# A change to a kernel

A Trainium2 kernel in raw Bass. Each change is traced through the code before it is run; then its result is given, and at the end why.

## The inputs

From the reference program:

~~~python
D_MODEL = 1024
BATCH = 1
SEQ = 256
DEPTH = 2
FOX_HEADS = 8
FOX_HEAD_DIM = 64
FOX_WIDTH = FOX_HEADS * FOX_HEAD_DIM
Q_BLOCK = 128
CONV_CHANNELS = D_MODEL // 2
CONV_WIDTH = 31
MLSTM_HEADS = 8
MLSTM_HEAD_DIM = 128
MLSTM_WIDTH = MLSTM_HEADS * MLSTM_HEAD_DIM
MLSTM_CONV_WIDTH = 4
MLSTM_CHUNK = 64
D_FF = 2816
N_EXPERTS = 8
TOP_K = 2
D_FF_EXPERT = 3584
EPS = 1e-6
IN0_WIDTH = 3 * FOX_WIDTH + FOX_HEADS + 2 * CONV_CHANNELS
IN1_WIDTH = 3 * MLSTM_WIDTH + 2 * MLSTM_HEADS
kernel_name = "fox_conformer_mlstm_moe_hybrid"
_drawn_inputs = setup_inputs
def setup_inputs(seed: int = 0) -> dict:
    key = jax.random.key(seed)
    ks = iter(jax.random.split(key, 32))
    def nrm(shape, scale):
        return jax.random.normal(next(ks), shape, jnp.float32) * scale
    def gain(n):
        return 1.0 + nrm((n,), 0.02)
    D = D_MODEL
    return {
        "x": nrm((BATCH, SEQ, D), 1.0),
        "l0_norm1_g": gain(D),
        "l0_w_in": nrm((D, IN0_WIDTH), D ** -0.5),
        "l0_b_f": 2.0 + nrm((FOX_HEADS,), 0.5),
        "l0_dw_w": nrm((CONV_WIDTH, CONV_CHANNELS), CONV_WIDTH ** -0.5),
        "l0_dw_b": nrm((CONV_CHANNELS,), 0.02),
        "l0_cln_g": gain(CONV_CHANNELS),
        "l0_cln_b": nrm((CONV_CHANNELS,), 0.02),
        "l0_w_out": nrm((FOX_WIDTH + CONV_CHANNELS, D), (FOX_WIDTH + CONV_CHANNELS) ** -0.5),
        "l0_norm2_g": gain(D),
        "l0_w_gate": nrm((D, D_FF), D ** -0.5),
        "l0_w_up": nrm((D, D_FF), D ** -0.5),
        "l0_w_down": nrm((D_FF, D), D_FF ** -0.5),
        "l1_norm1_g": gain(D),
        "l1_w_in": nrm((D, IN1_WIDTH), D ** -0.5),
        "l1_b_i": nrm((MLSTM_HEADS,), 0.1),
        "l1_b_f": 3.0 + nrm((MLSTM_HEADS,), 0.5),
        "l1_conv_w": nrm((MLSTM_CONV_WIDTH, MLSTM_WIDTH), MLSTM_CONV_WIDTH ** -0.5),
        "l1_conv_b": nrm((MLSTM_WIDTH,), 0.02),
        "l1_wq_head": nrm((MLSTM_HEADS, MLSTM_HEAD_DIM, MLSTM_HEAD_DIM), MLSTM_HEAD_DIM ** -0.5),
        "l1_wk_head": nrm((MLSTM_HEADS, MLSTM_HEAD_DIM, MLSTM_HEAD_DIM), MLSTM_HEAD_DIM ** -0.5),
        "l1_hnorm_g": gain(MLSTM_WIDTH),
        "l1_w_out": nrm((MLSTM_WIDTH, D), MLSTM_WIDTH ** -0.5),
        "l1_norm2_g": gain(D),
        "l1_router": nrm((D, N_EXPERTS), D ** -0.5),
        "l1_e_gate": nrm((N_EXPERTS, D, D_FF_EXPERT), D ** -0.5),
        "l1_e_up": nrm((N_EXPERTS, D, D_FF_EXPERT), D ** -0.5),
        "l1_e_down": nrm((N_EXPERTS, D_FF_EXPERT, D), D_FF_EXPERT ** -0.5),
        "final_norm_g": gain(D),
    }
def setup_inputs(seed=0):
    import zlib
    import numpy as np
    out = dict(_drawn_inputs(seed))
    spreads = {}
    factors = {'l1_b_i': 64.0,
     'l1_hnorm_g': 2.86,
     'final_norm_g': 7.426,
     'l0_cln_b': 2.674,
     'l1_norm2_g': 6.124}
    for name, (base, spread) in spreads.items():
        noise = np.random.default_rng([zlib.crc32(name.encode()), seed]).standard_normal(out[name].shape)
        drawn = base * np.exp(spread * noise) if base else spread * noise
        out[name] = __import__('jax').numpy.asarray(drawn.astype(out[name].dtype))
    for name, factor in factors.items():
        out[name] = (out[name] * factor).astype(out[name].dtype)
    return out
~~~

## The kernel

This version passes the check below. Parts that the changes do not touch are left out, as marked.

~~~python
from contextlib import ExitStack
import concourse.bass as bass
from concourse import mybir
ALU = mybir.AluOpType
ACT = mybir.ActivationFunctionType
AX_X = mybir.AxisListType.X
F32 = mybir.dt.float32
F32R = mybir.dt.float32r
I32 = mybir.dt.int32
P = 128
# ... lines 11 to 16 stand in the diff
ARENA = 19200
COLS = 4096
def bass_hybrid_trunk(nc, x, l0_norm1_g, l0_w_in, l0_b_f, l0_dw_w, l0_dw_b, l0_cln_g, l0_cln_b, l0_w_out,
                      l0_norm2_g, l0_w_gate, l0_w_up, l0_w_down, l1_norm1_g, l1_w_in, l1_b_i, l1_b_f,
                      l1_conv_w, l1_conv_b, l1_wq_head, l1_wk_head, l1_hnorm_g, l1_w_out, l1_norm2_g,
                      l1_router, l1_e_gate, l1_e_up, l1_e_down, final_norm_g, out):
    _, T, D = x.shape
    TT = T // P
    KD = D // P
    H = l0_b_f.shape[0]
    DH = 64
# ... lines 28 to 31 left out
    TAPS1 = l1_conv_w.shape[0]
    DFF = l0_w_gate.shape[1]
    NF = DFF // P
    NE, _, DFE = l1_e_gate.shape
    GROUPS = DFE // TILE
    CPG = TILE // P
# ... lines 38 to 40 left out
    def wide(w, c0, n):
        return w[:, c0:c0 + n].rearrange("(k p) n -> p k n", p=P)
    front = []
    for c0 in (3 * FW + H, 3 * FW + H + CC, 0, FW, 2 * FW):
        front.append([(wide(l0_w_in, c0, TILE), 0, TILE)])
    for half in range(2):
        front.append([(wide(l0_w_out, half * TILE, TILE), 0, TILE)])
    PAIRS = DFF // 256
    for p in range(PAIRS):
        front.append([(wide(l0_w_gate, p * 256, 256), 0, 256), (wide(l0_w_up, p * 256, 256), KD * 256, 256)])
    DOWNS = -(-NF // 4)
# ... lines 52 to 58 stand in the diff
        front.append([(wide(l1_w_out, half * TILE, TILE), 0, TILE)])
    T_GLU, T_Q, T_K, T_V, T_OUT0, T_PAIR = 0, 2, 3, 4, 5, 7
    T_DOWN = T_PAIR + PAIRS
# ... lines 62 to 74 stand in the diff
        arena_at = nc.sbuf_base
        arena = sb("arena", [P, ARENA])
        class Phase:
            def __init__(self):
                self.at = 0
            def __call__(self, name, shape, dt=F32):
                words = 1
                for n in shape[1:]:
                    words *= n
                t = nc.alloc_sbuf_tensor_at(name, shape, dt, offset=arena_at + 4 * self.at)
                self.at += words
                assert self.at <= ARENA, name
# ... lines 87 to 92 stand in the diff
        ch_mean = layers("ch_mean", [P, P])
        mask_qk = layers("mask_qk", [P, P])
        mask_kq = layers("mask_kq", [P, P])
        neg_sel = layers("neg_sel", [H, H, P])
# ... lines 97 to 101 left out
        prm = sb("prm", [P, P])
        dww = layers("dww", [P, P])
        wf = layers("wf", [P, KD, H])
        wif = layers("wif", [P, KD, 2 * H])
        wr = sb("wr", [P, KD, NE])
        bf0 = sb("bf0", [P, H])
        bif1 = sb("bif1", [P, 2 * H])
# ... lines 109 to 115 left out
        def region(start, *dims):
            n = 1
            for d in dims:
                n *= d
            v = work[:, start:start + n]
            if len(dims) == 2:
                v = v.rearrange("p (a b) -> p a b", a=dims[0])
            if len(dims) == 3:
                v = v.rearrange("p (a b c) -> p a b c", a=dims[0], b=dims[1])
            return v
# ... lines 126 to 131 left out
        lnc = region(5240, NC4, T)
        lnsq = region(6264, NC4, T)
        catT = region(7288, KD, T)
        probs = region(9336, 2, 3 * P)
        probsT = region(10104, 2, 3 * P)
        att = region(10872, TT, FW)
# ... lines 138 to 150 stand in the diff
        wts = region(13096, 2, 3 * P)
        num = region(0, TT, H, P + 1)
# ... lines 153 to 159 stand in the diff
        x_lo = moe("x_lo", [P, KD, CAP], F32R)
        h_hi = moe("h_hi", [P, 2, TILE], F32R)
        h_lo = moe("h_lo", [P, 2, TILE], F32R)
        ye = moe("ye", [P, D])
# ... lines 164 to 170 left out
        ps = [ctx.enter_context(nc.psum_tensor(f"bank{b}", [P, 512], F32)) for b in range(8)]
        G_NORM = [0, 8, 16, 24]
        C_DWB, C_CLNG, C_CLNB, C_CB1, C_HN, C_CW1 = 32, 36, 40, 44, 52, 60
# ... lines 174 to 177 left out
        def S3(i):
            return small[:, i, :].rearrange("p (t h) -> p t h", t=TT)
        landed = [sem(f"landed{i}") for i in range(RING)]
        tiles_used = sem("tiles_used")
# ... lines 182 to 192 left out
        sq_done = sem("sq_done")
        var_ready = sem("var_ready")
        rstd_ready = sem("rstd_ready")
        xn_ready = sem("xn_ready")
# ... lines 197 to 202 stand in the diff
        logf_ready = sem("logf_ready")
        cum_ready = sem("cum_ready")
        cum_copied = sem("cum_copied")
        cumT_ready = sem("cumT_ready")
# ... lines 207 to 227 left out
        pT_copied = sem("pT_copied")
        pv_ready = sem("pv_ready")
        att_ready = sem("att_ready")
        attT_ready = sem("attT_ready")
# ... lines 232 to 240 stand in the diff
        conv1_tap = sem("conv1_tap")
        uT_ready = sem("uT_ready")
        v1_ready = sem("v1_ready")
        v1_copied = sem("v1_copied")
        o1_ready = sem("o1_ready")
        og_ready = sem("og_ready")
# ... lines 247 to 293 left out
        ye_act = sem("ye_act")
        y_done = sem("y_done")
        y_added = sem("y_added")
        moe_done = sem("moe_done")
# ... lines 298 to 304 stand in the diff
        landed_at = []
        for t, parts in enumerate(front):
            slot_count[slot(t)] += 16 * len(parts)
            landed_at.append(slot_count[slot(t)])
# ... lines 309 to 313 left out
        order.append((2, GROUPS - 1))
        def expert_tile(q, n):
            j = q * NT + n
            s = (FRONT + j) % RING
# ... lines 318 to 323 stand in the diff
            for t in range(TT):
                sp.dma_start(xres[:, t, :], x[0, t * P:(t + 1) * P, :]).then_inc(x_in, 16)
            for dst, w in ((wf, wide(l0_w_in, 3 * FW, H)), (wif, wide(l1_w_in, 3 * D, 2 * H)), (wr, wide(l1_router, 0, NE))):
                sp.dma_start(dst[:, :, :], w).then_inc(small_in, 16)
# ... lines 328 to 335 stand in the diff
                    sp.dma_start(dst, src).then_inc(landed[slot(t)], 16)
            def load_expert(pair, q, e):
# ... lines 338 to 345 stand in the diff
                    if kind < 2:
                        src = row[:, g * TILE:(g + 1) * TILE]
                    else:
                        src = row[g * TILE:(g + 1) * TILE, :]
                    k = src.shape[0] // P
                    sp.dma_start(ring[:, s, :].rearrange("p (k n) -> p k n", k=k),
                                 src.rearrange("(k p) n -> p k n", p=P)).then_inc(landed[s], 16)
# ... lines 353 to 355 left out
            sp.wait_ge(flag_ready, 1)
# ... lines 357 to 362 left out
            for t in range(TT):
                sp.wait_ge(fin_ready, t + 1)
                sp.dma_start(out[0, t * P:(t + 1) * P, :], xn[:, t, :]).then_inc(stored, 16)
            sp.wait_ge(stored, 16 * TT)
        @block.gpsimd
        def _(pool):
            pool.memset(ident[:, :], 0.0).then_inc(pool_chain, 1)
# ... lines 370 to 407 left out
        def _(act):
# ... lines 409 to 420 left out
            act.dma_start(bif1[:, 0:H], l1_b_i.partition_broadcast(P)).then_inc(small_in, 16)
            act.dma_start(bif1[:, H:2 * H], l1_b_f.partition_broadcast(P)).then_inc(small_in, 16)
            def norm_squares(i):
# ... lines 424 to 429 left out
                for t in range(TT):
                    act.activation(xn[:, t, :], xres[:, t, :], ACT.Square,
                                   accum_out=ss[:, 0, t:t + 1]).then_inc(sq_done, 1)
            def norm_gains(i):
                for b in (0, 2):
                    act.wait_ge(xT_ready, 4 * i + b + 1)
# ... lines 436 to 441 stand in the diff
                act.wait_ge(act_chain, i + 1)
                act.activation(S(l), S(e), ACT.Ln, bias=1.0).then_inc(ln_ready, 1)
            norm_squares(0)
            act.wait_ge(prm_ready, 2)
            norm_gains(0)
            log_sigmoid_part(0, 1, 2, 3)
            for c in range(NC4):
                act.wait_ge(glu_ready, c + 1)
                act.activation(glu_sg[:, c, :], ps[1 + c][:, T:2 * T], ACT.Sigmoid).then_inc(sg_ready, 1)
            for c in range(NC4):
                act.wait_ge(qk_ready, c + 1)
                b = (5, 6, 7, 0)[c]
                act.activation(qT0[:, c, :], ps[b][:, 0:T], ACT.Copy, scale=DH ** -0.5).then_inc(qk_copied, 1)
                act.activation(kT0[:, c, :], ps[b][:, T:2 * T], ACT.Copy).then_inc(qk_copied, 1)
            for t in range(TT):
                act.wait_ge(v_ready, t + 1)
                act.activation(v0[:, t, :], ps[1 + t][:, :], ACT.Copy).then_inc(v_copied, 1)
            for h in range(H):
# ... lines 460 to 463 left out
                act.activation(probs[:, h % 2, 0:P], ps[b][:, 0:P], ACT.Exp, bias=S3(5)[:, 0, h:h + 1],
                               accum_out=S3(6)[:, 0, h:h + 1]).then_inc(exp_ready, 1)
                act.activation(probs[:, h % 2, P:3 * P], ps[b][:, P:3 * P], ACT.Exp, bias=S3(5)[:, 1, h:h + 1],
                               accum_out=S3(6)[:, 1, h:h + 1]).then_inc(exp_ready, 1)
# ... lines 468 to 472 left out
            act.wait_ge(ln_scaled, 1)
            for c in range(NC4):
                act.activation(catT[:, NC4 + c, :], conv[:, c, :], ACT.Silu, scale=prm[:, C_CLNG + c:C_CLNG + c + 1],
                               bias=prm[:, C_CLNB + c:C_CLNB + c + 1]).then_inc(convT_ready, 1)
# ... lines 477 to 509 stand in the diff
                act.activation(qT1[:, h, :], ps[b][:, 0:T], ACT.Copy).then_inc(qk1_copied, 1)
                act.activation(kT1[:, h, :], ps[b][:, T:2 * T], ACT.Copy, scale=P ** -0.5).then_inc(qk1_copied, 1)
            act.wait_ge(m_ready, 1)
            act.activation(S(21), S(20), ACT.Exp, scale=-1.0).then_inc(enm_ready, 1)
            def num_copy(h):
                act.wait_ge(num_ready, h + 1)
                act.activation(num[:, :, h, :], ps[5 + h % 2][:, :].rearrange("p (t d) -> p t d", t=TT)[:, :, 0:P + 1],
                               ACT.Copy).then_inc(num_copied, 1)
            for h in range(H):
# ... lines 519 to 521 left out
                act.activation(dec[:, h % 2, 0:2 * P], ps[3 + h % 2][:, 0:2 * P], ACT.Exp,
                               bias=S3(16)[:, 0, h:h + 1]).then_inc(act_chain, 1)
                act.activation(dec[:, h % 2, 2 * P:3 * P], ps[3 + h % 2][:, 2 * P:3 * P], ACT.Exp,
                               bias=S3(16)[:, 1, h:h + 1]).then_inc(dec_ready, 1)
# ... lines 526 to 531 left out
            for b in (0, 2):
                act.wait_ge(hcT_ready, b + 1)
                for k in (2 * b, 2 * b + 1):
                    act.activation(catT1[:, k, :], ps[4 + b][:, (k % 2) * T:(k % 2 + 1) * T], ACT.Copy,
                                   scale=prm[:, C_HN + k:C_HN + k + 1]).then_inc(hcT_act, 1)
            norm_squares(3)
            act.wait_ge(xn_ready, 8)
# ... lines 539 to 542 left out
            def expert(pair, q):
                def count(sem, n, per):
                    act.wait_ge(sem, pair * (2 * per) + (q * per + n))
                def hi(u):
                    s, at = expert_tile(q, u // 2)
                    if u % 2 == 0:
                        act.wait_ge(landed[s], pair * PER_PAIR + at)
                    count(split_used, u + 1, 2 * NT)
                    act.activation(w_hi[:, u % SPLITS, :], half_tile(s, u % 2), ACT.Copy).then_inc(hi_ready, 1)
# ... lines 552 to 585 left out
        def _(dve):
            links = [0]
            def link(ins):
                links[0] += 1
                ins.then_inc(dve_chain, 1)
                dve.wait_ge(dve_chain, links[0])
            def bc(ap, n):
                return ap.unsqueeze(2).broadcast_to([ap.shape[0], ap.shape[1], n])
            def both(ap):
                return ap.unsqueeze(1).broadcast_to([ap.shape[0], TT, ap.shape[1]])
            def norm_scale(i):
                dve.wait_ge(sq_done, 2 * i + 2)
                dve.tensor_scalar(ss[:, 1, :], ss[:, 0, :], 1.0 / D, EPS, ALU.mult, ALU.add).then_inc(var_ready, 1)
# ... lines 599 to 601 left out
                for t in range(TT):
                    dve.tensor_scalar(xn[:, t, :], xres[:, t, :], ss[:, 2, t:t + 1], None, ALU.mult).then_inc(xn_ready, 1)
            def norm_gains(i):
                for b in (1, 3):
                    dve.wait_ge(xT_ready, 4 * i + b + 1)
# ... lines 607 to 612 stand in the diff
                    half, t = n // 2, n % 2
                    v = xres[:, t, half * 512:(half + 1) * 512]
                    dve.tensor_tensor(v, v, ps[banks[n]][:, :], ALU.add).then_inc(res_added, 1)
            def neg_abs(i, z, az):
                dve.scalar_tensor_tensor(out=S(az), in0=S(z), scalar=-1.0, in1=S(z), op0=ALU.mult,
                                         op1=ALU.min).then_inc(absz_ready, 1)
            def log_f(i, z, l, lf):
                dve.wait_ge(ln_ready, i + 1)
                dve.scalar_tensor_tensor(out=S(lf), in0=S(z), scalar=0.0, in1=S(l), op0=ALU.min,
                                         op1=ALU.subtract).then_inc(logf_ready, 1)
            dve.wait_ge(prm_T, 1)
            dve.tensor_copy(prm[:, 0:N_ROWS1], ps[7][:, 0:N_ROWS1]).then_inc(prm_ready, 1)
# ... lines 625 to 629 left out
            dve.wait_ge(gate_pre, 1)
# ... lines 631 to 633 left out
            def glu(c):
# ... lines 635 to 637 left out
                dve.tensor_tensor(upad[:, c, PAD0:PAD0 + T], ps[1 + c][:, 0:T], glu_sg[:, c, :], ALU.mult).then_inc(u_ready, 1)
            glu(0)
            dve.wait_ge(cum_ready, 1)
            dve.tensor_copy(S(7), ps[0][:, 16:16 + TT * H]).then_inc(cum_copied, 1)
# ... lines 642 to 671 left out
            for h in range(H + 1):
# ... lines 673 to 678 left out
                if h == 5:
                    dve.wait_ge(conv_tap, NC4 * TAPS)
                    dve.wait_ge(ln_mean, 1)
                    dve.tensor_tensor(lnc, conv, ps[3][:, 0:T].unsqueeze(1).broadcast_to([P, NC4, T]),
                                      ALU.subtract).then_inc(lnc_ready, 1)
                if h == 7:
                    dve.wait_ge(ln_var, 1)
                    dve.tensor_scalar(lnvar, ps[4][:, 0:T], EPS, None, ALU.add).then_inc(lnvar_ready, 1)
# ... lines 687 to 690 left out
            dve.tensor_tensor(conv, lnc, lnvar.unsqueeze(1).broadcast_to([P, NC4, T]), ALU.mult).then_inc(ln_scaled, 1)
            dve.wait_ge(pv_ready, H)
            for t in range(TT):
                dve.tensor_tensor(att[:, t, :].rearrange("p (h d) -> p h d", h=H),
                                  ps[1 + t][:, :].rearrange("p (h d) -> p h d", h=H), bc(S3(8)[:, t, :], DH),
                                  ALU.mult).then_inc(att_ready, 1)
            dve.wait_ge(attT_ready, 2)
# ... lines 698 to 727 stand in the diff
            dve.wait_ge(cumT_ready, 2)
            link(dve.tensor_copy(aT[:, :], ps[0][0:H, 128:128 + T]))
            dve.tensor_tensor_scan(GT[:, :], aT[:, :], aT[:, :], 0.0, ALU.max, ALU.max).then_inc(gT_ready, 1)
            dve.wait_ge(gt_back, 1)
            dve.tensor_tensor(S(20), S(15), ps[0][:, 400:400 + TT * H], ALU.add).then_inc(m_ready, 1)
            for h in range(H):
# ... lines 734 to 736 left out
                dve.tensor_tensor(wts[:, h % 2, :], ps[1 + h % 2][:, 0:3 * P], dec[:, h % 2, :], ALU.mult).then_inc(w_ready, 1)
# ... lines 738 to 744 left out
            dve.wait_ge(og_ready, 4)
# ... lines 746 to 748 left out
            dve.tensor_tensor(hc, hc, og, ALU.mult).then_inc(hc_ready, 1)
            dve.wait_ge(hsq_ready, 2)
            link(dve.tensor_reduce(S(31), hsq.rearrange("p t (h d) -> p (t h) d", h=H), AX_X, ALU.add))
            dve.tensor_scalar(S(32), S(31), 1.0 / P, EPS, ALU.mult, ALU.add).then_inc(hvar_ready, 1)
            dve.wait_ge(hrstd_ready, 1)
            dve.wait_ge(hc_ready, 1)
            for t in range(TT):
                v = hc[:, t, :].rearrange("p (h d) -> p h d", h=H)
                dve.tensor_tensor(v, v, bc(S3(33)[:, t, :], P), ALU.mult).then_inc(hn_ready, 1)
# ... lines 758 to 793 left out
            def expert(pair, q, e, r=None):
                def count(sem, n, per):
                    dve.wait_ge(sem, pair * (2 * per) + (q * per + n))
                def lo(u):
                    s, _ = expert_tile(q, u // 2)
                    count(hi_ready, u + 1, 2 * NT)
                    dve.tensor_tensor(w_lo[:, u % SPLITS, :], half_tile(s, u % 2), w_hi[:, u % SPLITS, :].bitcast(F32),
                                      ALU.subtract).then_inc(lo_ready, 1)
# ... lines 802 to 837 left out
                for n in range(4):
                    count(y_done, n + 1, 4)
                    t, half = n // 2, n % 2
# ... lines 841 to 864 left out
        def _(pe):
            def arrived(t):
                pe.wait_ge(landed[slot(t)], landed_at[t])
            def turn(src, ready, i, done, frees=False):
                for b in range(4):
                    for k in (2 * b, 2 * b + 1):
                        for t in range(TT):
                            if b == 0 and k == 0:
                                pe.wait_ge(ready, 2 * i + t + 1)
                            last = pe.transpose(ps[4 + b][:, (k % 2) * T + t * P:(k % 2) * T + (t + 1) * P],
                                                src[:, t, k * P:(k + 1) * P], ident[:, :])
                            if frees and k == 0 and t == 0:
                                last.then_inc(tiles_used, 1)
                    last.then_inc(done, 1)
            def hT_wait(i):
                pe.wait_ge(hT_act, 4 * i + 4)
                pe.wait_ge(hT_dve, 4 * i + 4)
            def feature_major(o, w, c, frees=False):
                for k in range(KD):
                    last = pe.matmul(o, w[:, k, c * P:(c + 1) * P], hT[:, k, :], start=(k == 0), stop=(k == KD - 1))
                    if k == 0 and frees:
                        last.then_inc(tiles_used, 1)
                return last
            def token_major(o, w, t, src=hT, frees=False):
                for k in range(KD):
                    last = pe.matmul(o, src[:, k, t * P:(t + 1) * P], w[:, k, :], start=(k == 0), stop=(k == KD - 1))
                    if k == 0 and frees:
                        last.then_inc(tiles_used, 1)
                return last
# ... lines 894 to 897 left out
            def out_proj(stage, t0, src, banks):
                for n in range(4):
                    half, t = n // 2, n % 2
# ... lines 901 to 916 left out
            for c in range(NC4):
                feature_major(ps[1 + c][:, 0:T], tile(T_GLU, KD, TILE), c)
                feature_major(ps[1 + c][:, T:2 * T], tile(T_GLU + 1, KD, TILE), c,
                              frees=(c == NC4 - 1)).then_inc(glu_ready, 1)
# ... lines 921 to 941 left out
            def scores(h):
                lo, c, b = DH * (h % 2), h // 2, (0, 5)[h % 2]
# ... lines 944 to 960 left out
            def values(h):
                pe.wait_ge(pT_copied, h + 1)
                cols = slice(h * DH, (h + 1) * DH)
# ... lines 964 to 988 left out
            for j in range(FW // P):
                for t in range(TT):
                    last = pe.transpose(ps[(0, 5)[j // 2]][:, (j % 2) * T + t * P:(j % 2) * T + (t + 1) * P],
                                        att[:, t, j * P:(j + 1) * P], ident[:, :])
                if j % 2:
                    last.then_inc(attT_ready, 1)
            pe.wait_ge(attT_copied, 2)
# ... lines 996 to 1058 stand in the diff
            last.then_inc(gt_back, 1)
            arrived(T_QK1)
            w = tile(T_QK1, 2 * H, P)
            pe.wait_ge(v1_copied, 4)
            for h in range(H):
                b = (6, 7, 1, 2)[h % 4]
                pe.wait_ge(uT_ready, h + 1)
                if h == 3:
                    pe.wait_ge(og_ready, 1)
                if h >= 4:
# ... lines 1069 to 1075 stand in the diff
                if h >= 2:
                    pe.wait_ge(w_ready, h - 1)
                last = pe.matmul(s[:, 0:T], kT1[:, h, 0:P], qT1[:, h, :], start=True, stop=True)
                if h == 0:
                    last.then_inc(tiles_used, 1)
# ... lines 1081 to 1084 left out
                pe.matmul(e[:, T:T + P], ident[:, :], mask_kq[:, :], start=False, stop=True).then_inc(ex_ready, 1)
# ... lines 1086 to 1095 left out
            pe.wait_ge(og_ready, 4)
# ... lines 1097 to 1099 left out
                if i >= 1:
                    numerators(i - 1)
            turn(hc, hn_ready, 0, hcT_ready)
            pe.wait_ge(hcT_act, 4)
# ... lines 1104 to 1110 stand in the diff
            cumulate(ps[0][:, 64:64 + 2 * NE], S3(8)).then_inc(split_used, SPLITS - 1)
            pe.matmul(ps[0][:, 96:96 + NE], ones[:, :], S3(8)[:, 0, :], start=True, stop=False)
            pe.matmul(ps[0][:, 96:96 + NE], ones[:, :], S3(8)[:, 1, :], start=False, stop=True).then_inc(pos_ready, 1)
            def expert(pair, q):
# ... lines 1115 to 1131 left out
                for u in range(2 * NT):
# ... lines 1133 to 1150 left out
                    else:
# ... lines 1152 to 1154 left out
                        for kk in range(CPG // 2):
                            f = (u % 2) * (CPG // 2) + kk
                            rows = slice(f * P, (f + 1) * P)
                            first, final = g == 0 and f == 0, g == GROUPS - 1 and f == CPG - 1
# ... lines 1159 to 1173 left out
                for n in range(4):
                    t, half = n // 2, n % 2
# ... lines 1176 to 1195 left out
def kernel(**inputs):
# ... lines 1197 to 1202 left out
    for name in _INS:
        a = _np.ascontiguousarray(inputs[name])
        arrays[f"in_{name}_dram"] = a
        args.append(nc.dram_tensor(f"in_{name}_dram", a.shape, _mybir.dt.from_np(a.dtype), kind="ExternalInput").ap())
# ... lines 1207 to 1210 left out
~~~

## The check

Each version is built for the chip and then run in the instruction-level simulator with its race detector on. The run must end, and the outputs must be finite and agree with the reference within bounds. A version can fail by a data race, a semaphore race, a deadlock, NaN or inf, wrong values, a read of memory that it has not written, or a refusal by the build. The simulator fills memory that was never written with NaN and refuses most reads of bytes that still belong to an earlier tile. The race detector takes semaphore waits and drains, with what follows from them, as order. Queue order serves between TensorE's matmuls and transposes, except in the row-tile case below; on another engine it does not order a compute instruction's write after an earlier compute instruction's read, whatever the distance. It also counts as data races, when nothing orders them, two engines on one PSUM bank and 32-partition quadrant, reads included; two matmuls from different row tiles of one tiling mode into one bank and quadrant; and two Pool instructions in which different Q7 cores both read or both write the same 16 partitions, the cores being counted from each operand's start partition. A wait on an engine's compute instruction covers its earlier compute instructions. Most reads of SBUF or PSUM bytes last written under another tensor's name are refused, padding included.

## Change 1, to the kernel above

~~~diff
--- before.py
+++ after.py
@@ -11,6 +11,7 @@
 EPS = 1e-6
 NEG = -1e30
 CAP = 128
+LAYER_RING = 3
 RING = 6
 SPLITS = 3
 TILE = 512
@@ -52,7 +53,9 @@
     for t in range(DOWNS):
         n = min(4, NF - 4 * t)
         front.append([(l0_w_down[t * 512:t * 512 + n * P, :].rearrange("(k p) n -> p k n", p=P), 0, D)])
-    for c0 in range(0, 3 * D, TILE):
+    for c0 in range(0, D, TILE):
+        front.append([(wide(l1_w_in, c0, 256), 0, 256), (wide(l1_w_in, c0 + 256, 256), KD * 256, 256)])
+    for c0 in range(D, 3 * D, TILE):
         front.append([(wide(l1_w_in, c0, TILE), 0, TILE)])
     front.append([(l1_wq_head.rearrange("h d e -> d h e"), 0, P), (l1_wk_head.rearrange("h d e -> d h e"), H * P, P)])
     for half in range(2):
@@ -62,13 +65,24 @@
     T_U = T_DOWN + DOWNS
     T_V1, T_O1, T_QK1, T_OUT1 = T_U + 2, T_U + 4, T_U + 6, T_U + 7
     FRONT = T_OUT1 + 2
-    assert FRONT == len(front)
+    assert FRONT == len(front) and NF % 2 == 0 and FRONT % RING == LAYER_RING
+    halves = [(t, h) for t in range(T_PAIR, T_QK1) for h in range(2)
+              if t != T_U - 1 or 2 * h < NF - 4 * (DOWNS - 1)]
+    U_DOWN = 2 * PAIRS
+    U_IN1 = U_DOWN + NF // 2
+    HALVES = len(halves)
+    assert HALVES == U_IN1 + 12
+    WHOLE_TILES = T_PAIR + FRONT - T_QK1
     with ExitStack() as ctx:
         def sb(name, shape, dt=F32):
             return ctx.enter_context(nc.sbuf_tensor(name, shape, dt))
         def sem(name):
             return ctx.enter_context(nc.semaphore(name))
+        HALF = COLS // 2
+        ring_at = -(-nc.sbuf_base // 32) * 32
         ring = sb("ring", [P, RING, COLS])
+        assert nc.sbuf_base == ring_at + 4 * RING * COLS
+        l_w = nc.alloc_sbuf_tensor_at("l_w", [P, SPLITS, 2, HALF], F32R, offset=ring_at + 4 * LAYER_RING * COLS)
         xres = sb("xres", [P, TT, D])
         xn = sb("xn", [P, TT, D])
         hT = sb("hT", [P, KD, T])
@@ -87,6 +101,7 @@
                 return t
         layers, moe = Phase(), Phase()
         work = layers("work", [P, 13864])
+        n_lo = layers("n_lo", [P, KD, T], F32R)
         ident = sb("ident", [P, P])
         upper = sb("upper", [P, P])
         ones = sb("ones", [P, P])
@@ -138,13 +153,19 @@
         glu_sg = region(11896, NC4, T)
         lnvar = region(12920, T)
         lnrstd = region(13176, T)
-        hid = region(0, NF, T)
-        dsg = region(NF * T, 4, T)
+        def rounded(name, start, *dims):
+            return nc.alloc_sbuf_tensor_at(name, [P, *dims], F32R, offset=arena_at + 4 * start)
+        hid_hi = rounded("hid_hi", 0, NF, T)
+        hid_lo = rounded("hid_lo", NF * T, NF, T)
+        n_hi0 = rounded("n_hi0", 2 * NF * T, KD, T)
+        dsg = hT[:, 0:4, :].rearrange("p (b a) t -> p b (a t)", b=2)
+        hidf = hT[:, 4:8, :].rearrange("p (b a) t -> p b (a t)", b=2)
         PAD1 = TAPS1 - 1
         upad1 = region(0, KD, T + PAD1)
         uT = region(2072, KD, T)
         qT1 = region(4120, KD, T)
         kT1 = region(6168, KD, T)
+        n_hi1 = rounded("n_hi1", 4120, KD, T)
         v_aug = region(8216, TT, H, P + 1)
         og = region(10280, TT, D)
         dec = region(12328, 2, 3 * P)
@@ -153,7 +174,6 @@
         hc = region(4120, TT, D)
         hsq = region(6168, TT, D)
         catT1 = region(2072, KD, T)
-        HALF = COLS // 2
         w_hi = moe("w_hi", [P, SPLITS, HALF], F32R)
         w_lo = moe("w_lo", [P, SPLITS, HALF], F32R)
         x_hi = moe("x_hi", [P, KD, CAP], F32R)
@@ -197,6 +217,12 @@
         xT_ready = sem("xT_ready")
         hT_act = sem("hT_act")
         hT_dve = sem("hT_dve")
+        nhi_ready = sem("nhi_ready")
+        nlo_ready = sem("nlo_ready")
+        hTf_ready = sem("hTf_ready")
+        lhi_ready = sem("lhi_ready")
+        llo_ready = sem("llo_ready")
+        lsplit_used = sem("lsplit_used")
         gate_pre = sem("gate_pre")
         absz_ready = sem("absz_ready")
         ln_ready = sem("ln_ready")
@@ -232,9 +258,12 @@
         attT_copied = sem("attT_copied")
         proj_ready = sem("proj_ready")
         res_added = sem("res_added")
-        gu_ready = sem("gu_ready")
+        gate_ready = sem("gate_ready")
+        up_ready = sem("up_ready")
         dsg_ready = sem("dsg_ready")
-        hid_ready = sem("hid_ready")
+        hidf_ready = sem("hidf_ready")
+        hidhi_ready = sem("hidhi_ready")
+        hidlo_ready = sem("hidlo_ready")
         pads_ready = sem("pads_ready")
         u1_ready = sem("u1_ready")
         u1_copied = sem("u1_copied")
@@ -298,7 +327,7 @@
         fin_ready = sem("fin_ready")
         stored = sem("stored")
         def slot(t):
-            return t % RING
+            return t if t < RING else t % LAYER_RING
         def tile(t, k, n):
             return ring[:, slot(t), 0:k * n].rearrange("p (k n) -> p k n", k=k)
         slot_count = [0] * RING
@@ -318,6 +347,14 @@
             return s, slot_count[s] + 16 * (j // RING + 1)
         def half_tile(s, h):
             return ring[:, s, h * HALF:(h + 1) * HALF]
+        def wait_split_input(engine, n):
+            t, h = halves[n]
+            if h == 0:
+                engine.wait_ge(landed[slot(t)], landed_at[t])
+            if n < SPLITS:
+                engine.wait_ge(tiles_used, LAYER_RING + n + 1)
+            else:
+                engine.wait_ge(lsplit_used, n - SPLITS + 1)
         block = ctx.enter_context(nc.Block())
         @block.sync
         def _(sp):
@@ -328,8 +365,11 @@
             sp.wait_ge(params_in, 16 * 11)
             sp.wait_ge(small_in, 16 * 6)
             for t, parts in enumerate(front):
-                if t >= RING:
-                    sp.wait_ge(tiles_used, t - RING + 1)
+                last = [s for s in range(t) if slot(s) == slot(t)]
+                if last and T_PAIR <= last[-1] < T_QK1:
+                    sp.wait_ge(llo_ready, sum(s <= last[-1] for s, _ in halves))
+                elif last:
+                    sp.wait_ge(tiles_used, sum(s < T_PAIR or s >= T_QK1 for s in range(last[-1] + 1)))
                 for src, off, n in parts:
                     k = src.shape[1]
                     dst = ring[:, slot(t), off:off + k * n].rearrange("p (k n) -> p k n", k=k)
@@ -338,8 +378,10 @@
                 for n, (kind, g) in enumerate(order):
                     j = q * NT + n
                     s, _ = expert_tile(q, n)
-                    if j < RING:
-                        sp.wait_ge(tiles_used, FRONT + j - RING + 1)
+                    if j < RING - LAYER_RING:
+                        sp.wait_ge(lsplit_used, HALVES)
+                    elif j < RING:
+                        sp.wait_ge(tiles_used, WHOLE_TILES + j - RING + 1)
                     sp.wait_ge(lo_ready, pair * (4 * NT) + (2 * j + 2))
                     w = (l1_e_gate, l1_e_up, l1_e_down)[kind]
                     row = w[bass.ds(e, 1), :, :].rearrange("a r c -> (a r) c")
@@ -436,6 +478,16 @@
                     for k in (2 * b, 2 * b + 1):
                         act.activation(hT[:, k, :], ps[4 + b][:, (k % 2) * T:(k % 2 + 1) * T], ACT.Copy,
                                        scale=prm[:, G_NORM[i] + k:G_NORM[i] + k + 1]).then_inc(hT_act, 1)
+            def norm_hi(i, n_hi):
+                for k in range(KD):
+                    if k % 2 == 0:
+                        act.wait_ge(xT_ready, 4 * i + k // 2 + 1)
+                    act.activation(n_hi[:, k, :], ps[4 + k // 2][:, (k % 2) * T:(k % 2 + 1) * T], ACT.Copy,
+                                   scale=prm[:, G_NORM[i] + k:G_NORM[i] + k + 1]).then_inc(nhi_ready, 1)
+            def hi(n):
+                t, h = halves[n]
+                wait_split_input(act, n)
+                act.activation(l_w[:, n % SPLITS, 0, :], half_tile(slot(t), h), ACT.Copy).then_inc(lhi_ready, 1)
             def log_sigmoid_part(i, az, e, l):
                 act.wait_ge(absz_ready, i + 1)
                 act.activation(S(e), S(az), ACT.Exp).then_inc(act_chain, 1)
@@ -477,33 +529,53 @@
             act.wait_ge(attT_ready, 1)
             act.activation(catT[:, 0:2, :].rearrange("p a b -> p (a b)"), ps[0][:, :], ACT.Copy).then_inc(attT_copied, 1)
             norm_squares(1)
-            norm_gains(1)
-            for c in range(NF):
-                act.wait_ge(gu_ready, c + 1)
-                if c >= 4:
-                    act.wait_ge(hid_ready, c - 3)
-                act.activation(dsg[:, c % 4, :], ps[c % 4][:, 0:T], ACT.Silu).then_inc(dsg_ready, 1)
+            for n in range(SPLITS - 1):
+                hi(n)
+            norm_hi(1, n_hi0)
+            for n in range(U_IN1):
+                hi(n + SPLITS - 1)
+                p = n // 2
+                if n < U_DOWN and n % 2 == 0:
+                    act.wait_ge(gate_ready, p + 1)
+                    if p >= 2:
+                        act.wait_ge(hidf_ready, p - 1)
+                    act.activation(dsg[:, p % 2, :], ps[n % 4][:, :], ACT.Silu).then_inc(dsg_ready, 1)
+                elif n < U_DOWN:
+                    act.wait_ge(hidf_ready, p + 1)
+                    act.activation(hid_hi[:, 2 * p:2 * p + 2, :].rearrange("p a t -> p (a t)"), hidf[:, p % 2, :],
+                                   ACT.Copy).then_inc(hidhi_ready, 1)
             norm_squares(2)
-            norm_gains(2)
+            norm_hi(2, n_hi1)
             act.wait_ge(pads_ready, 2)
-            for c in range(KD // 2):
-                act.wait_ge(u1_ready, c + 1)
-                act.activation(upad1[:, 2 * c:2 * c + 2, PAD1:PAD1 + T],
-                               ps[1 + c][:, :].rearrange("p (a b) -> p a b", a=2), ACT.Copy).then_inc(u1_copied, 1)
-            log_sigmoid_part(1, 11, 12, 13)
-            for n in range(4):
-                act.wait_ge(v1_ready, n + 1)
-                half, t = n // 2, n % 2
-                act.activation(v_aug[:, t, 4 * half:4 * half + 4, 0:P],
-                               ps[(5, 6, 7, 1)[n]][:, :].rearrange("p (h d) -> p h d", h=4), ACT.Copy).then_inc(v1_copied, 1)
-            for c in range(KD):
-                act.wait_ge(conv1_tap, (TAPS1 - 1) * KD + c + 1)
-                act.activation(uT[:, c, :], uT[:, c, :], ACT.Silu,
-                               bias=prm[:, C_CB1 + c:C_CB1 + c + 1]).then_inc(uT_ready, 1)
-            for n in range(4):
-                act.wait_ge(o1_ready, n + 1)
-                half, t = n // 2, n % 2
-                act.activation(og[:, t, half * 512:half * 512 + 512], ps[2 + n][:, :], ACT.Sigmoid).then_inc(og_ready, 1)
+            for n in range(12):
+                if n + SPLITS - 1 < 12:
+                    hi(U_IN1 + n + SPLITS - 1)
+                if n < 4:
+                    act.wait_ge(u1_ready, n + 1)
+                    act.activation(upad1[:, 2 * n:2 * n + 2, PAD1:PAD1 + T],
+                                   ps[1 + n][:, :].rearrange("p (a b) -> p a b", a=2), ACT.Copy).then_inc(u1_copied, 1)
+                if n == 0:
+                    for k in range(KD):
+                        act.activation(hT[:, k, :], ps[4 + k // 2][:, (k % 2) * T:(k % 2 + 1) * T], ACT.Copy,
+                                       scale=prm[:, G_NORM[2] + k:G_NORM[2] + k + 1]).then_inc(hTf_ready, 1)
+                if n == 4:
+                    log_sigmoid_part(1, 11, 12, 13)
+                if n in (5, 7):
+                    for m in (n - 5, n - 4):
+                        act.wait_ge(v1_ready, m + 1)
+                        half, t = m // 2, m % 2
+                        act.activation(v_aug[:, t, 4 * half:4 * half + 4, 0:P],
+                                       ps[(5, 6, 7, 1)[m]][:, :].rearrange("p (h d) -> p h d", h=4), ACT.Copy).then_inc(v1_copied, 1)
+                if n == 8:
+                    for c in range(KD):
+                        act.wait_ge(conv1_tap, (TAPS1 - 1) * KD + c + 1)
+                        act.activation(uT[:, c, :], uT[:, c, :], ACT.Silu,
+                                       bias=prm[:, C_CB1 + c:C_CB1 + c + 1]).then_inc(uT_ready, 1)
+                if n in (9, 11):
+                    for m in (n - 9, n - 8):
+                        act.wait_ge(o1_ready, m + 1)
+                        half, t = m // 2, m % 2
+                        act.activation(og[:, t, half * 512:half * 512 + 512], ps[2 + m][:, :], ACT.Sigmoid).then_inc(og_ready, 1)
             for h in range(H):
                 act.wait_ge(qk1_ready, h + 1)
                 b = (6, 7, 1, 2)[h % 4]
@@ -607,6 +679,18 @@
                     for k in (2 * b, 2 * b + 1):
                         dve.tensor_scalar(hT[:, k, :], ps[4 + b][:, (k % 2) * T:(k % 2 + 1) * T],
                                           prm[:, G_NORM[i] + k:G_NORM[i] + k + 1], None, ALU.mult).then_inc(hT_dve, 1)
+            def norm_lo(i, n_hi):
+                for k in range(KD):
+                    if k % 2 == 0:
+                        dve.wait_ge(nhi_ready, KD * (i - 1) + k + 2)
+                    dve.scalar_tensor_tensor(out=n_lo[:, k, :], in0=ps[4 + k // 2][:, (k % 2) * T:(k % 2 + 1) * T],
+                                             scalar=prm[:, G_NORM[i] + k:G_NORM[i] + k + 1],
+                                             in1=n_hi[:, k, :].bitcast(F32), op0=ALU.mult, op1=ALU.subtract).then_inc(nlo_ready, 1)
+            def lo(n):
+                t, h = halves[n]
+                dve.wait_ge(lhi_ready, n + 1)
+                dve.tensor_tensor(l_w[:, n % SPLITS, 1, :], half_tile(slot(t), h), l_w[:, n % SPLITS, 0, :].bitcast(F32),
+                                  ALU.subtract).then_inc(llo_ready, 1)
             def add_residual(stage, banks):
                 for n in range(4):
                     dve.wait_ge(proj_ready, 4 * stage + n + 1)
@@ -698,30 +782,51 @@
             dve.tensor_copy(catT[:, 2:4, :].rearrange("p a b -> p (a b)"), ps[5][:, :]).then_inc(attT_copied, 1)
             add_residual(0, (0, 1, 2, 3))
             norm_scale(1)
-            norm_gains(1)
-            for c in range(NF):
-                dve.wait_ge(dsg_ready, c + 1)
-                dve.tensor_tensor(hid[:, c, :], ps[c % 4][:, T:2 * T], dsg[:, c % 4, :], ALU.mult).then_inc(hid_ready, 1)
+            for n in range(SPLITS - 1):
+                lo(n)
+            norm_lo(1, n_hi0)
+            for n in range(U_IN1):
+                lo(n + SPLITS - 1)
+                p = n // 2
+                if n < U_DOWN and n % 2:
+                    dve.wait_ge(up_ready, p + 1)
+                    dve.wait_ge(dsg_ready, p + 1)
+                    if p >= 2:
+                        dve.wait_ge(hidlo_ready, p - 1)
+                    dve.tensor_tensor(hidf[:, p % 2, :], ps[n % 4][:, :], dsg[:, p % 2, :], ALU.mult).then_inc(hidf_ready, 1)
+                elif 0 < n <= U_DOWN:
+                    dve.wait_ge(hidhi_ready, p)
+                    v = slice(2 * p - 2, 2 * p)
+                    dve.tensor_tensor(hid_lo[:, v, :].rearrange("p a t -> p (a t)"), hidf[:, (p - 1) % 2, :],
+                                      hid_hi[:, v, :].bitcast(F32).rearrange("p a t -> p (a t)"), ALU.subtract).then_inc(hidlo_ready, 1)
             add_residual(1, (4, 5, 6, 7))
             norm_scale(2)
-            norm_gains(2)
-            dve.wait_ge(gate_pre, 2)
-            gates = ps[0][:, 0:2 * TT * H].rearrange("p (t g) -> p t g", t=TT)
-            link(dve.tensor_tensor(S3(9), gates[:, :, 0:H], both(bif1[:, 0:H]), ALU.add))
-            link(dve.tensor_tensor(S3(10), gates[:, :, H:2 * H], both(bif1[:, H:2 * H]), ALU.add))
-            neg_abs(1, 10, 11)
-            for c in range(KD // 2):
-                dve.wait_ge(u1_copied, c + 1)
-            for j in range(TAPS1):
-                for c in range(KD):
-                    w = prm[:, C_CW1 + j * KD + c:C_CW1 + j * KD + c + 1]
+            norm_lo(2, n_hi1)
+            def conv1_taps(first, last):
+                for n in range(first, last):
+                    j, c = n // KD, n % KD
+                    w = prm[:, C_CW1 + n:C_CW1 + n + 1]
                     if j == 0:
                         dve.tensor_scalar(uT[:, c, :], upad1[:, c, 0:T], w, None, ALU.mult).then_inc(conv1_tap, 1)
                     else:
                         dve.wait_ge(conv1_tap, KD * (j - 1) + c + 1)
                         dve.scalar_tensor_tensor(out=uT[:, c, :], in0=upad1[:, c, j:j + T], scalar=w,
                                                  in1=uT[:, c, :], op0=ALU.mult, op1=ALU.add).then_inc(conv1_tap, 1)
-            log_f(1, 10, 13, 14)
+            for n in range(12):
+                if n + SPLITS - 1 < 12:
+                    lo(U_IN1 + n + SPLITS - 1)
+                if n == 3:
+                    dve.wait_ge(gate_pre, 2)
+                    gates = ps[0][:, 0:2 * TT * H].rearrange("p (t g) -> p t g", t=TT)
+                    link(dve.tensor_tensor(S3(9), gates[:, :, 0:H], both(bif1[:, 0:H]), ALU.add))
+                    link(dve.tensor_tensor(S3(10), gates[:, :, H:2 * H], both(bif1[:, H:2 * H]), ALU.add))
+                    neg_abs(1, 10, 11)
+                    for c in range(KD // 2):
+                        dve.wait_ge(u1_copied, c + 1)
+                if 4 <= n < 8:
+                    conv1_taps(KD * TAPS1 * (n - 4) // 4, KD * TAPS1 * (n - 3) // 4)
+                if n == 5:
+                    log_f(1, 10, 13, 14)
             dve.wait_ge(cum_ready, 2)
             link(dve.tensor_copy(S(15), ps[0][:, 64:64 + TT * H]))
             dve.tensor_tensor(S(16), S(9), S(15), ALU.subtract).then_inc(cum_copied, 1)
@@ -996,63 +1101,85 @@
             pe.wait_ge(convT_ready, NC4)
             out_proj(0, T_OUT0, catT, (0, 1, 2, 3))
             turn(xn, xn_ready, 1, xT_ready, frees=True)
-            hT_wait(1)
-            for c in range(NF):
-                t = T_PAIR + c // 2
-                if c % 2 == 0:
-                    arrived(t)
-                if c >= 4:
-                    pe.wait_ge(hid_ready, c - 3)
-                w = tile(t, 2 * KD, 256)
-                feature_major(ps[c % 4][:, 0:T], w[:, 0:KD, :], c % 2, frees=(c % 2 == 0 and c > 0))
-                feature_major(ps[c % 4][:, T:2 * T], w[:, KD:2 * KD, :], c % 2).then_inc(gu_ready, 1)
-            for f in range(NF):
-                if f % 4 == 0:
-                    arrived(T_DOWN + f // 4)
-                pe.wait_ge(hid_ready, f + 1)
-                w = tile(T_DOWN + f // 4, 4, D)
-                for n in range(4):
-                    half, t = n // 2, n % 2
-                    last = pe.matmul(ps[4 + n][:, :], hid[:, f, t * P:(t + 1) * P], w[:, f % 4, half * 512:(half + 1) * 512],
-                                     start=(f == 0), stop=(f == NF - 1))
-                    if f % 4 == 0 and n == 0:
-                        last.then_inc(tiles_used, 1)
-                    if f == NF - 1:
+            def three(o, aw, start, stop):
+                (a, b) = aw
+                first = pe.matmul(o, a[0], b[0], start=start, stop=False)
+                pe.matmul(o, a[0], b[1], start=False, stop=False)
+                return first, pe.matmul(o, a[1], b[0], start=False, stop=stop)
+            def norm_chunk(i, k):
+                pe.wait_ge(nlo_ready, KD * (i - 1) + k + 1)
+            def half_feature(n, o, n_hi, norm=None):
+                w = [l_w[:, n % SPLITS, part, :].rearrange("p (k n) -> p k n", k=KD) for part in range(2)]
+                pe.wait_ge(llo_ready, n + 1)
+                for c in range(2):
+                    for k in range(KD):
+                        if norm and c == 0:
+                            norm_chunk(norm, k)
+                        cols = slice(c * P, (c + 1) * P)
+                        first, last = three(o[:, c * T:(c + 1) * T], ([v[:, k, cols] for v in w], [n_hi[:, k, :], n_lo[:, k, :]]),
+                                            k == 0, k == KD - 1)
+                        if n > 0 and c == 0 and k == 0:
+                            first.then_inc(lsplit_used, 1)
+                return last
+            for n in range(U_DOWN):
+                if n >= 4:
+                    if n % 2 == 0:
+                        pe.wait_ge(dsg_ready, n // 2 - 1)
+                    else:
+                        pe.wait_ge(hidf_ready, n // 2 - 1)
+                half_feature(n, ps[n % 4], n_hi0, 1 if n == 0 else None).then_inc((gate_ready, up_ready)[n % 2], 1)
+            for n in range(U_DOWN, U_IN1):
+                pe.wait_ge(hidlo_ready, n - U_DOWN + 1)
+                pe.wait_ge(llo_ready, n + 1)
+                w = [l_w[:, n % SPLITS, part, :].rearrange("p (k n) -> p k n", k=2) for part in range(2)]
+                for m in range(4):
+                    half, t = m // 2, m % 2
+                    for kk in range(2):
+                        f = 2 * (n - U_DOWN) + kk
+                        cols = slice(half * 512, (half + 1) * 512)
+                        first, last = three(ps[4 + m][:, :], ([v[:, f, t * P:(t + 1) * P] for v in (hid_hi, hid_lo)],
+                                                              [v[:, kk, cols] for v in w]), f == 0, f == NF - 1)
+                        if m == 0 and kk == 0:
+                            first.then_inc(lsplit_used, 1)
+                    if n == U_IN1 - 1:
                         last.then_inc(proj_ready, 1)
-            turn(xn, xn_ready, 2, xT_ready, frees=True)
-            hT_wait(2)
-            token_major(ps[0][:, 0:2 * H], wif, 0)
-            token_major(ps[0][:, 2 * H:4 * H], wif, 1).then_inc(gate_pre, 1)
-            for c in range(KD):
-                if c % 4 == 0:
-                    arrived(T_U + c // 4)
-                last = feature_major(ps[1 + c // 2][:, (c % 2) * T:(c % 2 + 1) * T], tile(T_U + c // 4, KD, TILE), c % 4,
-                                     frees=(c == 4))
-                if c % 2:
-                    last.then_inc(u1_ready, 1)
-            for n in range(4):
-                half, t = n // 2, n % 2
-                if t == 0:
-                    arrived(T_V1 + half)
-                if n == 3:
-                    pe.wait_ge(u1_copied, 1)
-                token_major(ps[(5, 6, 7, 1)[n]][:, :], tile(T_V1 + half, KD, TILE), t, frees=(t == 0)).then_inc(v1_ready, 1)
+            turn(xn, xn_ready, 2, xT_ready)
+            for c in range(KD // 2):
+                half_feature(U_IN1 + c, ps[1 + c], n_hi1, 2 if c == 0 else None).then_inc(u1_ready, 1)
+                if c == 1:
+                    pe.wait_ge(hTf_ready, KD)
+                    token_major(ps[0][:, 0:2 * H], wif, 0)
+                    token_major(ps[0][:, 2 * H:4 * H], wif, 1).then_inc(gate_pre, 1)
+            def half_tokens(n, banks, ready):
+                w = [l_w[:, n % SPLITS, part, :].rearrange("p (k n) -> p k n", k=KD // 2) for part in range(2)]
+                pe.wait_ge(llo_ready, n + 1)
+                h = halves[n][1]
+                for t in range(TT):
+                    for kk in range(KD // 2):
+                        k = h * (KD // 2) + kk
+                        first, last = three(ps[banks[t]][:, :], ([v[:, k, t * P:(t + 1) * P] for v in (n_hi1, n_lo)],
+                                                                 [v[:, kk, :] for v in w]), k == 0, k == KD - 1)
+                        if t == 0 and kk == 0:
+                            first.then_inc(lsplit_used, 1)
+                    if h == 1:
+                        last.then_inc(ready, 1)
+            half_tokens(U_IN1 + 4, (5, 6), v1_ready)
+            half_tokens(U_IN1 + 5, (5, 6), v1_ready)
+            pe.wait_ge(u1_copied, 1)
+            half_tokens(U_IN1 + 6, (7, 1), v1_ready)
+            half_tokens(U_IN1 + 7, (7, 1), v1_ready)
             pe.wait_ge(logf_ready, 2)
             cumulate(ps[0][:, 64:64 + 2 * H], S3(14)).then_inc(cum_ready, 1)
-            for n in range(4):
-                half, t = n // 2, n % 2
-                if t == 0:
-                    arrived(T_O1 + half)
-                if n == 0:
-                    pe.wait_ge(u1_copied, 4)
-                if n == 3:
-                    pe.wait_ge(v1_copied, 1)
-                token_major(ps[2 + n][:, :], tile(T_O1 + half, KD, TILE), t, frees=(t == 0)).then_inc(o1_ready, 1)
-                if n == 1:
-                    pe.wait_ge(cum_copied, 2)
-                    for tt in range(TT):
-                        last = pe.transpose(ps[0][0:H, P + tt * P:P + (tt + 1) * P], S3(16)[:, tt, :], ident[:, :])
-                    last.then_inc(cumT_ready, 1)
+            pe.wait_ge(u1_copied, 4)
+            half_tokens(U_IN1 + 8, (2, 3), o1_ready)
+            half_tokens(U_IN1 + 9, (2, 3), o1_ready)
+            pe.wait_ge(cum_copied, 2)
+            for tt in range(TT):
+                last = pe.transpose(ps[0][0:H, P + tt * P:P + (tt + 1) * P], S3(16)[:, tt, :], ident[:, :])
+            last.then_inc(cumT_ready, 1)
+            pe.wait_ge(v1_copied, 1)
+            half_tokens(U_IN1 + 10, (4, 5), o1_ready)
+            half_tokens(U_IN1 + 11, (4, 5), o1_ready)
             pe.wait_ge(gT_ready, 1)
             for t in range(TT):
                 last = pe.transpose(ps[0][:, 400 + t * H:400 + (t + 1) * H], GT[:, t * P:(t + 1) * P], ident[0:H, 0:H])
@@ -1069,7 +1196,7 @@
                     pe.wait_ge(qk1_copied, 2 * (h - 3))
                 last = pe.matmul(ps[b][:, 0:T], w[:, h, :], uT[:, h, :], start=True, stop=True)
                 if h == 0:
-                    last.then_inc(tiles_used, 1)
+                    last.then_inc(lsplit_used, 1)
                 pe.matmul(ps[b][:, T:2 * T], w[:, H + h, :], uT[:, h, :], start=True, stop=True).then_inc(qk1_ready, 1)
             def decay_and_scores(h):
                 s, e = ps[1 + h % 2], ps[3 + h % 2]
@@ -1104,7 +1231,7 @@
             pe.wait_ge(hcT_dve, 4)
             out_proj(2, T_OUT1, catT1, (0, 1, 2, 3))
             turn(xn, xn_ready, 3, xT_ready, frees=True)
-            hT_wait(3)
+            hT_wait(1)
             token_major(ps[0][:, 0:NE], wr, 0)
             token_major(ps[0][:, NE:2 * NE], wr, 1).then_inc(logits_ready, 1)
             pe.wait_ge(mask_ready, 1)
~~~

### Trace

1. The diff in order.
- Constants: `LAYER_RING = 3`. The first two `l1_w_in` tiles become two 256-column halves. `halves`, `U_DOWN`, `U_IN1`, `HALVES` and `WHOLE_TILES` are new.
- `l_w` (F32R) is laid over ring slots 3 to 5. `n_lo` joins `layers`. `hid_hi`, `hid_lo`, `n_hi0` and `n_hi1` are laid over `work`. `dsg` and `hidf` become views of `hT`.
- Semaphores: nine net additions; `gu_ready` and `hid_ready` go.
- `slot(t)`, `wait_split_input`, and the SP waits for front and expert tiles change.
- ACT: `norm_hi`, `hi`, and new loops. DVE: `norm_lo`, `lo`, split conv taps.
- PE: `three`, `half_feature`, `half_tokens`; `turn` 2 loses `frees`; the QK1 increment moves to `lsplit_used`; `hT_wait(3)` becomes `hT_wait(1)`.

2. Constants. NF = 22, PAIRS = 11, DOWNS = 6. T_DOWN = 18, T_U = 24, T_V1 = 26, T_O1 = 28, T_QK1 = 30, T_OUT1 = 31, FRONT = 33, and 33 % 6 = 3. Halves: 22 for pairs. Tiles 18 to 23 give 11, because tile 23 has only h = 0 (2h < 2). Tiles 24 to 29 give 12. The total is 45, with U_DOWN = 22 and U_IN1 = 33, so the asserts hold. WHOLE_TILES = 7 + 33 - 30 = 10.

3. Overlay on the ring. `l_w` is 3*2*2048 = 12288 words per partition, exactly slots 3 to 5, and `l_w[n]` is slot 3+n. Can ACT overwrite a tile still being read? For n = 0, 1, 2 the wait is `tiles_used` 4, 5, 6, meaning tiles 3, 4, 5 are finished. After tile 5 no front tile uses those slots (`t % LAYER_RING`). For n = 3 the wait is `lsplit_used` 1, raised by the first matmul of half 1, so half 0 is finished. For n = 44 the wait is 42, the first matmul of half 42, so half 41 is finished. DVE's part 1 write follows `lhi_ready`, so it inherits this order. Closed.

4. Reloading slots 0 to 2. Tile 6 waits `tiles_used` 1, tile 7 waits 2, tile 8 waits 3. Tile 9 follows tile 6 and waits 7, which `turn(..., 1, ..., frees=True)` supplies. Tile 10 follows tile 7 and waits `llo_ready` 2. Tile 30 follows tile 27. `llo_ready` implies `lhi_ready`, so both readers are done. Tile 7's two DMAs take slot 1's count from 16 to 48, and the full total is awaited. ACT waits only at h = 0; DVE inherits the landing through `lhi_ready`. Tile 23 fills only the first 2048 words, and only that half is read.

5. Handing over to the experts. `lsplit_used` gets 44 increments from halves 1 to 44 and one from QK1's first matmul: 45 = HALVES. Expert tiles j = 0, 1, 2 use slots 3, 4, 5 after that. `tiles_used` gets 7 through `turn` 1, then an eighth when the first score matmul ends QK1. j = 3, 4, 5 wait 8, 9, 10 for slots 0, 1, 2, which held tiles 30, 31, 32. The body of `out_proj` is left out, but the constants agree with one release for each tile. Expert DMAs rewrite full slots as `ring`, so name ownership returns.

6. Norm split. ACT reads bank 4+k//2 for k and k+1; DVE waits `nhi_ready` KD*(i-1)+k+2 at even k, so both ACT reads of that bank are over. PE waits `nlo_ready` chunk by chunk, up to 8, then 16. Can ACT's third read of banks 4 to 7 (`hTf_ready`) meet DVE? It follows `u1_ready` 1, whose matmuls waited for all sixteen `nlo_ready`. PE waits `hTf_ready` 8 at c = 1, before bank 4 is written at c = 3 and banks 5 and 6 later. No bank conflict.

7. Gate and up. Half n writes bank n%4 as two complete 256-column groups. At n = 4 PE waits `dsg_ready` 1 (ACT left bank 0), at n = 5 `hidf_ready` 1 (DVE left bank 1), and at n = 20 `dsg_ready` 9, which covers pair 8 in bank 0. At n = 0, `llo_ready` 1 comes after `add_residual(0)` in DVE's queue; the stated check says such a wait covers earlier instructions. `dsg[p%2]` is rewritten after `hidf_ready` p-1, and `hidf[p%2]` after `hidlo_ready` p-1, itself after `hidhi_ready`. The last `hidlo` is at n = 22, which `0 < n <= U_DOWN` includes.

8. Down. PE half 22 waits `hidlo_ready` 1, half 32 waits 11. Four groups sit in separate banks 4 to 7, with one start and one stop each across 22 chunks. The banks' last readers were `norm_lo`. Down tiles are [4, 1024], so a half is two whole chunks, as the k=2 view takes it. Residual addition, `xn_ready` and `turn` 2 follow.

9. Deadlock through the two-ahead splits. At trip 0 ACT does `hi(2)`: tile 8 has landed and `tiles_used` 6 is reachable without ACT going further. At trip 1 `hi(3)` needs PE to start half 1, and `llo_ready` 2 is already given. At trip 32 `hi(34)` needs the start of half 32; all eleven `hidlo` are behind DVE by then. At layer 1 trip 0, `hi(35)` needs the start of half 33, fed by `norm_lo(2)`. At trip 8, `hi(43)` needs the start of half 41, after `logf_ready` 2: DVE issues that at trip 5, from ACT's trip 4. The Silu then waits `conv1_tap` 32, complete at DVE trip 7, which needed `hi(42)` from ACT trip 7. ACT trip 9 does `hi(44)`, DVE leaves its loop and gives `cum_copied` 2, and PE proceeds to halves 43 and 44. No cycle.

10. V and O. Each tile is [8, 512], so half h is k = 4h to 4h+3; accumulation spans two calls with `start` only at k = 0 and one bank per t. V uses banks 5, 6, 7, 1, with bank 1 after `u1_copied` 1. O uses 2, 3 after `u1_copied` 4, and 4, 5 with `v1_copied` 1 freeing bank 5. `v1_ready` and `o1_ready` each reach 4. The u1 tile's halves hold 256 columns, matching its new front layout and `ps[1 + c]`.

11. Overlays in `work`. `hid_hi` is 0 to 5632, `hid_lo` to 11264, `n_hi0` to 13312, below 13864. Layer 0's `catT`, `att` and `lnc` are finished before `turn` 1 completes. `n_hi1` at 4120 to 6168 is written after `turn` 2, past the down matmuls. `upad1` ends at 2072 and `uT` at 4120, so neither touches `n_hi1`; `qT1` replaces it only after `qk1_ready`. `og` and `v_aug` data are rewritten as `work`. `hid_lo` now covers `v_aug`; the Pool fill of its extra column and its wait are left out, so no finding rests there.

12. Arena room. `n_lo` ends at 15912; the printed `layers` items bring it to 17640 of 19200 words. Several lines are left out, so no total can be formed. Total SBUF is unchanged. The later part of the `moe` layout is also unprinted.

13. Operands and numbers. Products use F32R on both sides, with operands written as F32R. `norm_lo` has one PSUM tensor input, as the Trainium skill's PSUM page allows for VectorE. `three` drops only lo times lo. Gate logits keep fp32 `hT` and `wif`. `hT_act` and `hT_dve` are now raised for norms 0 and 3 only, reaching 8, which `hT_wait(1)` asks.

14. Weighing. No printed line gives a fault. The riskiest new access is ACT's write of `l_w` over live ring slots, closed by `engine.wait_ge(tiles_used, LAYER_RING + n + 1)` and `lsplit_used`. What remains is the unprinted Pool fills and arena tail. The forecast is a pass.

Verdict before the run: it passes the check (chance of passing: 82 in 100).

### Result

The version passed the check.

## Why change 1 passed

A near version failed with a data race:

~~~text
PsumBankConflict: PSUM bank conflict (core 0): DVE READ(bank4) and the earlier Activation READ(bank4) both use PSUM bank 4, partitions 0-31, and nothing orders them: the earlier instruction is Activation instruction #65 and engine DVE is only synchronized with Activation instructions through #64.
Prior Instruction I-921 : ACT Activation out=[dt.float32r@n_hi0_66_set+256:[[2048, 128], [1, 256]]] in=[dt.float32@bank4_set+256:[[512, 128], [1, 256]], 0, dt.float32@prm_set+9:[[128, 128], [1, 1]], 0] func=ActivationFunctionType.Copy  update:S[nhi_ready]++1
[cut]
~~~

From that version to this one:

~~~diff
--- before.py
+++ after.py
@@ -682,5 +682,6 @@
             def norm_lo(i, n_hi):
                 for k in range(KD):
-                    dve.wait_ge(nhi_ready, KD * (i - 1) + k + 1)
+                    if k % 2 == 0:
+                        dve.wait_ge(nhi_ready, KD * (i - 1) + k + 2)
                     dve.scalar_tensor_tensor(out=n_lo[:, k, :], in0=ps[4 + k // 2][:, (k % 2) * T:(k % 2 + 1) * T],
                                              scalar=prm[:, G_NORM[i] + k:G_NORM[i] + k + 1],
~~~

The near version broke in the norm split. ACT's `norm_hi` and DVE's `norm_lo` both read the transposed activations in banks 4 to 7, and each bank holds two chunks, k and k+1. `norm_lo` waits at each even k for `nhi_ready` to reach `KD * (i - 1) + k + 2`. For i = 1, k = 0 that is 2, so both ACT reads of bank 4 are over before DVE's first.

The near version waited for `KD * (i - 1) + k + 1`, which is 1. DVE could then read bank 4 while ACT read chunk 1 from it. The message names that read: `n_hi0` at +256, `bank4` at +256, `prm` at +9, which is `G_NORM[1]` (8) + 1. DVE was synchronized with Activation only through #64, and the read was #65. The element order alone was right, for chunk 0 of `n_hi0` was finished; the bank was not free.

The rule comes from the stated check and the message: two engines on one PSUM bank and 32-partition quadrant need an order, reads included. The Trainium skill's PSUM page says the same of the chip, where ScalarE-read with VectorE-read collides.

The later `hTf_ready` reads are safe because they follow `u1_ready` 1, whose matmuls waited for `nlo_ready` up to 16.

The trace in hindsight. The forecast was right. Step 6 decided it: it gives the wait `KD*(i-1)+k+2` at even k and concludes that both ACT reads of the bank are over, which is exactly what the near version lacked. Step 14 ranked the `l_w` overlay as riskier; step 3 closed that one too.



Steps 5, 11 and 12 touched left-out lines: the `out_proj` body, the Pool fill of the extra column of `v_aug`, and the tail of the arena. Step 13 counts `hT_act` and `hT_dve` with unprinted calls for norm 3. The pass settles all of these for the simulator, including whether the added `n_lo` fits the arena. It settles nothing about a run on the chip.

To carry over. When two engines each read chunks of one PSUM bank in the same 32-partition quadrant, check that the second engine's wait covers every access of the first engine to that bank and quadrant that does not itself follow the second engine's read, not only the chunk whose value it needs.
